# A change to a kernel

A Trainium2 kernel in raw Bass. Each change is traced through the code before it is run; then its result is given, and at the end why.

## The inputs

From the reference program:

~~~python
D_MODEL = 1024
BATCH = 1
SEQ = 1024
DEPTH = 1
N_META = 16
GRID_W = 64
BRANCH_W = D_MODEL // 2
D_MIX = 3 * BRANCH_W
NORM_EPS = 1e-6
NA_HD = 64
NA_HEADS = BRANCH_W // NA_HD
WIN_R = 8
WIN_C = 16
GLA_HEADS = 4
GLA_DV = BRANCH_W // GLA_HEADS
GLA_DK = GLA_DV // 2
GLA_KW = GLA_HEADS * GLA_DK
GLA_LR = 16
GLA_NORMALIZER = 16.0
GLA_CHUNK = 64
GLA_NORM_EPS = 1e-5
RW_N = 64
RW_HEADS = BRANCH_W // RW_N
RW_W_LORA = 64
RW_A_LORA = 64
RW_V_LORA = 32
RW_GN_EPS = 64e-5
CONV_W = 3
NA_COLS = 4 * BRANCH_W
GLA_COLS = 2 * GLA_KW + 2 * BRANCH_W + 2 * GLA_LR
RW_SHIFT_COLS = 3 * BRANCH_W + 2 * RW_W_LORA + 2 * RW_A_LORA
RW_COLS = RW_SHIFT_COLS + BRANCH_W
P_IN = NA_COLS + GLA_COLS + RW_COLS
_first_inputs = first_inputs
_narrow_inputs = first_inputs
DEPTH_2 = 2
N_MIXERS = 2
HEAD_DIM = 64
N_Q_HEADS = D_MODEL // HEAD_DIM
N_KV_HEADS = N_Q_HEADS // 4
GQA_GROUP = N_Q_HEADS // N_KV_HEADS
WINDOW = 128
BLOCK = 128
ROT_DIM = HEAD_DIM // 4
ROPE_THETA = 500000.0
def setup_inputs(seed=0):
    out = dict(first_inputs(seed))
    for name, value in second_inputs(seed + 1).items():
        if name != "x":
            out[name + "_2"] = value
    return out
def setup_inputs(seed=0):
    import zlib
    import numpy as np
    out = dict(_drawn_inputs(seed))
    spreads = {}
    factors = {'attn_sink_2': 64.0, 'lru_b_rgate_2': 55.421, 'lru_b_igate_2': 33.595}
    for name, (base, spread) in spreads.items():
        noise = np.random.default_rng([zlib.crc32(name.encode()), seed]).standard_normal(out[name].shape)
        drawn = base * np.exp(spread * noise) if base else spread * noise
        out[name] = __import__('jax').numpy.asarray(drawn.astype(out[name].dtype))
    for name, factor in factors.items():
        out[name] = (out[name] * factor).astype(out[name].dtype)
    return out
~~~

## The kernel

This version passes the check below. Parts that the changes do not touch are left out, as marked.

~~~python
from contextlib import ExitStack, contextmanager
import numpy as np
import concourse.bass as bass
from concourse import mybir
F32 = mybir.dt.float32
I32 = mybir.dt.int32
U32 = mybir.dt.uint32
ALU = mybir.AluOpType
ACT = mybir.ActivationFunctionType
AX = mybir.AxisListType
P = 128
D = 1024
KD = D // P
SEQ = 1024
# ... lines 15 to 19 left out
NT = SEQ // P
NC = SEQ // CH
# ... lines 22 to 28 left out
QUARTER = P // 4
# ... lines 30 to 37 left out
NE, FF, CAP = 16, 1024, 128
HALF_FF = FF // 2
SLABS = 24
# ... lines 41 to 43 left out
        self.sem, self.n = sem, 0
    def up(self, by=1):
        self.n += by
        return self.sem, by
    def now(self):
        return self.sem, self.n
# ... lines 50 to 65 left out
    def sem(self, name):
        t = Tally(self.ctx.enter_context(self.nc.semaphore(f"{name}_{self.number}")))
        self.tallies.append(t)
        return t
# ... lines 70 to 72 left out
        for first in [n for n in numbers if n - 1 not in numbers]:
# ... lines 74 to 83 left out
        st = Stage(k, sb, ctx)
        yield st
        st.restart()
def constants(k, sb):
    gp, done = k.nc.gpsimd, k.constants_done
# ... lines 89 to 96 left out
        gp.affine_select(out=ap, in_=ap, compare_op=ALU.is_ge, fill=0.0, base=base, pattern=[[col, cols]],
                         channel_multiplier=part).then_inc(*done.up())
# ... lines 99 to 111 left out
    k.first = [sb(f"first_block{i}", [P, KD, P], F32) for i in range(2)]
# ... lines 113 to 117 left out
    for q in range(4):
        at = slice(QUARTER * q, QUARTER * q + NE)
        gp.wait_ge(*done.now())
        gp.tensor_tensor(fold[:, :], fold[:, :], c["ident"][:, at], ALU.add).then_inc(*done.up())
    return c
def block_one_norm(k, c, ps, io, hnT, sb):
    nc = k.nc
    with stage(k, sb) as st:
# ... lines 126 to 130 left out
        g_in, zeroed, eps_set = st.sem("norm_g_in"), st.sem("hnT_zeroed"), st.sem("eps_set")
# ... lines 132 to 149 left out
        def scalar(ac):
            ac.preload_act_table_set("natural_log_exp_and_others")
            for i in range(n + 1):
                if i < n:
                    u, r = i % 4, rows[i]
                    ac.wait_ge(x_in[u].sem, 16 * (i // 4 + 1))
                    ac.activation(dump[u][0:r, :], xt[u][0:r, :], ACT.Square,
                                  accum_out=stat[u][0:r, 0:1]).then_inc(*squared.up())
                if i >= 1:
# ... lines 159 to 162 left out
                    ac.activation(stat[u][0:r, 0:1], stat[u][0:r, 0:1], ACT.Ln, bias=eps[0:r, :],
                                  scale=1.0 / D).then_inc(*logged.up())
# ... lines 165 to 199 left out
def project(pe, ps, w, src, spans, banks, out_rows=P):
# ... lines 201 to 215 left out
def attention_branch(k, c, ps, io, hnT, mix, sb):
    nc = k.nc
    with stage(k, sb) as st:
# ... lines 219 to 264 left out
        at = {}
# ... lines 266 to 539 left out
        def scalar(ac):
# ... lines 541 to 551 left out
            for t in range(steps + 2):
# ... lines 553 to 559 left out
                if t < steps:
                    fill_scalar(ac, t)
                    ac.wait_ge(maxed.sem, t + 1)
                    for i in (2 * t, 2 * t + 1):
                        w = LONG[item(i)[1]] * WIDE
                        ac.activation(s_sb[i % 6][:, 0:w], s_sb[i % 6][:, 0:w], ACT.Exp, bias=stat[t % 3][:, 1, i % 2:i % 2 + 1],
                                      accum_out=stat[t % 3][:, 2, i % 2:i % 2 + 1]).then_inc(*exped.up())
# ... lines 567 to 584 left out
        def vector(ve):
            scale = CH ** -0.5
# ... lines 587 to 636 left out
    for d, at in ((0, 0), (1, CH - 1)):
# ... lines 638 to 652 left out
def gla_branch(k, c, ps, io, hnT, mix, sb):
    nc = k.nc
    with stage(k, sb) as st:
# ... lines 656 to 659 left out
        gd, up = st.sb("gla_gd", [48, COLS]), st.sb("gla_up", [48, 2 * P])
# ... lines 661 to 667 left out
        S = [st.sb(f"gla_state{d}", [P, NC + 2, P]) for d in range(2)]
# ... lines 669 to 706 left out
        def tokens(ch):
# ... lines 708 to 946 left out
        def root_scalar(ac, p):
            for j in range(2):
                for h in range(2):
                    s = slice(512 * j, 512 * j + 512)
                    ready(ac, "sum", p, j, h)
                    ac.activation(tmp[h][:, s], bank("sum", p, j, h)[:, :], ACT.Ln, bias=eps[:, 0:1],
                                  scale=1.0 / P).then_inc(*done("sum", p, j, h))
# ... lines 954 to 1040 left out
        def decay_vector(ve, p, j):
            n, first = len(chunks_of(j)), chunks_of(j)[0]
            for d in range(2):
                at = (1, NC)[d] if j == 0 else first + 1 - 2 * d
# ... lines 1045 to 1138 left out
def rwkv_branch(k, c, ps, io, hnT, mix, sb):
    nc = k.nc
    with stage(k, sb) as st:
# ... lines 1142 to 1153 left out
        S, eps = st.sb("rw_state", [P, 2, CH]), st.sb("rw_eps", [P, 1])
# ... lines 1155 to 1443 left out
        def v_turn_tensor(pe, G):
            L = Lane(G)
            pe.wait_ge(a_copied.sem, G + 1)
            for i in range(L.n):
                for d in range(2):
                    at = CH * (L.first[d] + i)
# ... lines 1450 to 1627 left out
        def chain_tensor(pe, G, i):
# ... lines 1629 to 1636 left out
            at = (i, L.n - 1 - i)
# ... lines 1638 to 1775 left out
        def alpha_scalar(ac, p, d):
# ... lines 1777 to 1782 left out
            ac.activation(by_chunk(excl), KB[d][:, :, slot_b(d)], ACT.Identity, bias=vec["one_k_a"][:, col],
                          scale=vec["k_a"][:, col]).then_inc(*alpha_k.up())
# ... lines 1785 to 1828 left out
        def between_scalar(ac, p):
# ... lines 1830 to 1853 left out
            if new:
# ... lines 1855 to 1868 left out
                ac.activation(nrm[:, s0], nrm[:, s0], ACT.Exp, scale=-0.5).then_inc(*rooted.up())
# ... lines 1870 to 1930 left out
        def masks_vector(ve, G, d):
# ... lines 1932 to 1934 left out
            for h in range(2):
                ve.tensor_tensor(L.SC[:, d, h], L.bank[h][:, 0:L.n * P].rearrange("p (c t) -> p c t", t=P),
                                 mask[:, :].unsqueeze(1).broadcast_to([P, L.n, P]), ALU.mult).then_inc(*masked.up())
# ... lines 1938 to 1960 left out
        def qpd_vector(ve, G):
# ... lines 1962 to 1966 left out
            ve.tensor_tensor(L.part(5).rearrange("p (u t) -> p u t", t=CH),
                             L.bank[0][:, 0:2 * L.n * CH].rearrange("p (u t) -> p u t", t=CH),
                             eye[:, :].unsqueeze(1).broadcast_to([P, 2 * L.n, CH]), ALU.add).then_inc(*p_ready.up())
# ... lines 1970 to 1977 left out
        def chain_vector(ve, G, i):
# ... lines 1979 to 1983 left out
            at = (i, L.n - 1 - i)
# ... lines 1985 to 2198 left out
def block_one_out(k, ps, io, mix, X, sb):
    nc = k.nc
    with stage(k, sb) as st:
        BLOCKS, HALF_K, PAIRS = 12, 6, 4
        wt, first = st.sb("out_w", [P, BLOCKS, D]), st.sb("out_first", [P, BLOCKS, 4 * P])
# ... lines 2204 to 2245 left out
        bank = lambda p, name: ps[BANK[p][name]]
        left, right = slice(0, 512), slice(512, 1024)
        weight = lambda b, cols: w_first[:, cols] if b == 0 else wt[:, b, cols]
# ... lines 2249 to 2335 left out
        def vector(ve):
            def sum_weights():
                for j in range(HALF_K):
# ... lines 2339 to 2344 left out
                    ve.tensor_tensor(weight(j, right), weight(j, right), weight(j, left), ALU.subtract).then_inc(*w_summed.up())
                for j in range(HALF_K):
                    ve.wait_ge(w_in[HALF_K + j][1].sem, 16)
                    ve.wait_ge(w_summed.sem, w_summed_at(f"t1_{j}"))
                    ve.tensor_tensor(w_sum[:, 0, j, :], weight(HALF_K + j, right), weight(j, right),
                                     ALU.subtract).then_inc(*w_summed.up())
                for j in range(HALF_K):
                    ve.wait_ge(w_summed.sem, w_summed_at(f"t2_{j}"))
                    ve.tensor_tensor(w_sum[:, 1, j, :], w_sum[:, 0, j, :], weight(j, left), ALU.subtract).then_inc(*w_summed.up())
                for j in range(HALF_K):
                    ve.wait_ge(w_in[HALF_K + j][0].sem, 16)
                    ve.tensor_tensor(w_sum[:, 2, j, :], w_sum[:, 0, j, :], weight(HALF_K + j, left),
# ... lines 2357 to 2409 left out
        def scalar(ac):
# ... lines 2411 to 2415 left out
            def squares(t, ready):
                s = stat[t]
                for h, name in ready:
                    ac.wait_ge(joined.sem, joined_at(t // 2, name))
                    cols = slice(512 * h, 512 * h + 512)
                    ac.activation(dump[:, cols], h_rows[t % 4][:, cols], ACT.Square, accum_out=s[:, h:h + 1]).then_inc(*squared.up())
            def root(t):
                s = stat[t]
                ac.wait_ge(totalled.sem, t + 1)
                ac.activation(s[:, 2:3], s[:, 2:3], ACT.Ln, bias=eps[:, :], scale=1.0 / D).then_inc(*logged.up())
                ac.wait_ge(*logged.now())
                ac.activation(s[:, 3:4], s[:, 2:3], ACT.Exp, scale=-0.5).then_inc(*rooted.up())
# ... lines 2428 to 2453 left out
def transpose_x(nc, c, ps, X, xT, st, x_in=None):
# ... lines 2455 to 2458 left out
    def tensor(pe):
        for i in range(2 * NT):
# ... lines 2461 to 2465 left out
            for b in range(4):
                m = pe.transpose(ps[i % 8][:, b * P:b * P + P], X[:, t, (4 * h + b) * P:(4 * h + b + 1) * P],
                                 c["ident"][:, :])
# ... lines 2469 to 2483 left out
def windowed_attention(k, c, ps, io, X, mix, sb):
    nc = k.nc
    with stage(k, sb) as st:
# ... lines 2487 to 2533 left out
        bank = lambda p, name: ps[(made_at(p, name) - 1) % 4]
        first, second = slice(0, 512), slice(512, 1024)
# ... lines 2536 to 2546 left out
        def norm_step(i, after):
            t, j = (i - after - LAG) // 8, (i - after - LAG) % 8
# ... lines 2549 to 2554 left out
        def setup_gpsimd(gp):
# ... lines 2556 to 2558 left out
            for base, col, part in ((0, 1, -1), (2 * P, -1, 1)):
                gp.wait_ge(*g.now())
                gp.affine_select(out=mask[:, :], in_=mask[:, :], compare_op=ALU.is_ge, fill=NEG, base=base,
# ... lines 2562 to 2728 left out
        def join(ve, out, a, b, op=ALU.add):
            ve.tensor_tensor(out, a, b, op).then_inc(*joined.up())
        def join_raw(ve, s, a, b, op=ALU.add):
# ... lines 2732 to 2773 left out
        def tensor(pe):
            pe.wait_ge(rotated.sem, LATE)
            pe.wait_ge(vtaken.sem, NT)
            for i in range(STEPS):
# ... lines 2778 to 2802 left out
                if 2 <= i < n + 2:
                    u, qb, pair = items[i - 2]
                    for h in range(2):
                        pe.wait_ge(spread.sem, 2 * (i - 2) + h + 1)
                        for z in range(len(blocks_of(qb))):
                            x = pe.transpose(ps[2 * u + h][:, z * P:(z + 1) * P], s_sb[u][:, h, z * P:(z + 1) * P],
                                             c["ident"][:, :])
# ... lines 2810 to 2820 left out
        def scalar(ac):
            ac.preload_act_table_set("natural_log_exp_and_others")
            ac.wait_ge(g.sem, g.n)
            for i in range(STEPS):
# ... lines 2825 to 2830 left out
                if 1 <= i < n + 1:
# ... lines 2832 to 2835 left out
                    for h in range(2):
                        ac.activation(s_sb[u][:, h, 0:w], s_sb[u][:, h, 0:w], ACT.Exp, bias=stat[u][:, 2 + h:3 + h],
                                      accum_out=stat[u][:, 4 + h:5 + h]).then_inc(*exped.up())
# ... lines 2839 to 2845 left out
                if t is not None:
# ... lines 2847 to 2849 left out
                    ac.activation(y[(t + 1) % 2][:, :], y[t % 2][:, :], ACT.Square, bias=lst[:, 3:4],
                                  accum_out=lst[:, 4:5]).then_inc(*squared.up())
                    ac.wait_ge(*squared.now())
                    ac.activation(lst[:, 4:5], lst[:, 4:5], ACT.Ln, bias=lst[:, 7:8], scale=1.0 / D).then_inc(*l_chain.up())
                    ac.wait_ge(*l_chain.now())
                    ac.activation(lst[:, 5:6], lst[:, 4:5], ACT.Exp, scale=-0.5).then_inc(*rooted.up())
                t = norm_step(i, 3)
                if t is not None and t < NT - 1:
                    ac.wait_ge(shifted.sem, t + 1)
                    ac.activation(y[t % 2][:, :], y[t % 2][:, :], ACT.Identity, bias=lst[:, 6:7],
                                  scale=lst[:, 5:6]).then_inc(*normed.up())
        def vector(ve):
            ve.wait_ge(g.sem, g.n)
            ve.wait_ge(rotated.sem, LATE)
            for i in range(STEPS):
# ... lines 2865 to 2888 left out
                if out_step(i) and out_step(i)[2] == 6:
# ... lines 2890 to 2896 left out
                    ve.scalar_tensor_tensor(y[t % 2][:, s], X[:, t, s], ALPHA, ps[6 + half][:, :], ALU.mult, ALU.add,
                                            accum_out=lst[:, half:half + 1]).then_inc(*out_taken.up())
# ... lines 2899 to 2921 left out
        def gpsimd(gp):
            def set_sink(i):
                u, qb, pair = items[i]
                head = 8 * (pair // 4) + pair % 4
                gp.tensor_copy(s_sb[u][:, :, width(qb):width(qb) + 1],
                               sink[:, head:head + 5:4].unsqueeze(2)).then_inc(*sunk.up())
# ... lines 2928 to 2954 left out
def lru(k, c, ps, io, X, mix, sb):
    nc = k.nc
    with stage(k, sb) as st:
# ... lines 2958 to 2972 left out
        small_in, zeroed, series, grown = st.sem("l_small_in"), st.sem("l_zeroed"), st.sem("l_series"), st.sem("l_series_exp")
        w_in, wg_in, wo_in, ln_in = [st.sem(f"l_w_in{i}") for i in range(3)], st.sem("l_wg_in"), st.sem("l_wo_in"), st.sem("ln_in")
        projected, raw_copied, convolved, gated_in, gates = (st.sem(n) for n in (
            "projected", "raw_copied", "convolved", "gates_in", "gates"))
        logged, scaled_in, decayed, tanhed, moved, united, rooted, first, scanned = (st.sem(n) for n in (
            "logged", "scaled_in", "decayed", "tanhed", "moved", "united", "rooted", "first", "scanned"))
# ... lines 2979 to 2989 left out
        def setup_gpsimd(gp):
            gp.memset(raw[:, :, :], 0.0).then_inc(*zeroed.up())
            gp.wait_ge(*zeroed.now())
            gp.memset(eps[:, :], LN_EPS).then_inc(*zeroed.up())
        def setup_scalar(ac):
            ac.wait_ge(series.sem, 1)
            ac.activation(sm[0][:, :, :], sm[0][:, :, :], ACT.Exp).then_inc(*grown.up())
            ac.wait_ge(zeroed.sem, 2)
# ... lines 2998 to 3048 left out
        def tensor(pe):
            def blocks(n, kind):
                for x in range(2):
                    m = 4 * n + 2 * kind + x
                    pe.wait_ge(w_in[m % 3].sem, 16 * (m // 3 + 1))
                    if kind == 0 and n and x == 0:
                        pe.wait_ge(gates.sem, 16 * n)
# ... lines 3056 to 3059 left out
            def gate_products(n):
# ... lines 3061 to 3063 left out
                for u, (x, z) in enumerate(lanes):
                    for q in range(2):
                        for j, (col, w) in enumerate(HALVES):
                            s = 2 * (2 * u + q) + j
                            if s >= 4:
                                pe.wait_ge(gates.sem, 16 * n + s - 3)
# ... lines 3070 to 3077 left out
            pe.wait_ge(gates.sem, 64)
# ... lines 3079 to 3096 left out
        def scalar(ac):
# ... lines 3098 to 3109 left out
            def gelu_sigmoid(n):
                for x in range(2):
                    for j, (col, w) in enumerate(HALVES):
                        s = slice(col, col + w)
                        ac.wait_ge(gpoly.sem, 2 * (4 * n + 2 * x + j + 1))
                        ac.activation(gT[:, 2 * n + x, s], gT[:, 2 * n + x, s], ACT.Sigmoid,
                                      scale=2 * (2 / np.pi) ** 0.5).then_inc(*gsig.up())
            def gate_sigmoids(n):
                for u, (x, z) in enumerate(lanes):
# ... lines 3119 to 3121 left out
                    for q, dst in enumerate((rr, ii)):
                        for j, (col, w) in enumerate(HALVES):
                            s = 2 * (2 * u + q) + j
                            ac.wait_ge(gated_in.sem, 16 * n + s + 1)
                            ac.activation(dst[u][:, col:col + w], ps[s % 4][:, :], ACT.Sigmoid,
                                          bias=bg[:, q, z, 2 * n + x:2 * n + x + 1]).then_inc(*gates.up())
# ... lines 3128 to 3136 left out
            def roots(n):
                for u in range(4):
                    ac.wait_ge(united.sem, 4 * n + u + 1)
                    ac.activation(rr[u][:, :], rr[u][:, :], ACT.Sqrt, scale=-1.0).then_inc(*rooted.up())
# ... lines 3141 to 3148 left out
            for t in range(NT):
                s = lst[t % 2]
                ac.wait_ge(meaned.sem, t + 1)
                ac.activation(sq[:, :], y[t % 2], ACT.Square, bias=s[:, 3:4], accum_out=s[:, 4:5]).then_inc(*squared.up())
                ac.wait_ge(*squared.now())
                ac.activation(s[:, 4:5], s[:, 4:5], ACT.Ln, bias=eps[:, :], scale=1.0 / D).then_inc(*l_chain.up())
                ac.wait_ge(*l_chain.now())
                ac.activation(s[:, 5:6], s[:, 4:5], ACT.Exp, scale=-0.5).then_inc(*rstd.up())
        def vector(ve):
# ... lines 3158 to 3183 left out
            for n in range(N):
# ... lines 3185 to 3187 left out
                for u, (x, z) in enumerate(lanes):
                    ve.wait_ge(gates.sem, 16 * n + 4 * (u + 1))
# ... lines 3190 to 3197 left out
                for u, (x, z) in enumerate(lanes):
                    at = 0 if z == 0 else SEQ - 1
                    back = slice(0, SEQ) if z == 0 else slice(SEQ - 1, None, -1)
                    ve.wait_ge(rooted.sem, 4 * n + u + 1)
                    ve.memset(rr[u][:, at:at + 1], 1.0).then_inc(*first.up())
# ... lines 3203 to 3211 left out
            for t in range(NT):
# ... lines 3213 to 3217 left out
                for h in range(2):
                    cols = slice(512 * h, 512 * h + 512)
                    ve.scalar_tensor_tensor(y[t % 2][:, cols], X[:, t, cols], ALPHA, ps[2 * (t % 4) + h][:, :], ALU.mult,
                                            ALU.add, accum_out=s[:, h:h + 1]).then_inc(*out_taken.up())
# ... lines 3222 to 3247 left out
def moe(k, c, ps, io, layer, X, rows, out, sb):
    nc = k.nc
    with stage(k, sb) as st:
# ... lines 3251 to 3256 left out
        affT, top = st.sb("m_aff", [NE, SEQ]), st.sb("m_top", [NE, CAP])
        at, atf = st.sb("m_top_at", [NE, CAP], U32), st.sb("m_top_at_float", [NE, CAP])
        gates, tokens = st.sb("m_gates", [P, NE]), st.sb("m_tokens", [P, NE], I32)
        stat, aff = [st.sb(f"m_st{i}", [P, 6]) for i in range(NT)], st.sb("m_aff_tiles", [P, NT, NE + 1])
        SLOTS, FAST = 4 + NT, 2
        places, counts = st.sb("m_places", [P, P]), [st.sb(f"m_counts{x}", [P, NT, SLOTS]) for x in range(FAST)]
        row0 = st.sb("m_row", [P, SEQ])
        rank, junk, chosen = st.sb("m_rank", [P, FAST, NT]), [st.sb(f"m_junk{i}", [P, 512]) for i in range(4)], st.sb("m_chosen", [P, NT, P])
        landed = [st.sem(f"slab_landed{i}") for i in range(SLABS + 4)]
        rows_out, taken, brought, row_in = (st.sem(n) for n in ("rows_out", "logits_taken", "logits_turned", "row_in"))
        turned, even, odd, logits, maxed, exped, inverted, affed, aff_turned, aff_taken = (st.sem(n) for n in (
            "turned", "even_copied", "odd_copied", "logits", "maxed", "exped", "inverted", "affed", "aff_turned", "aff_taken"))
        topped, top_turned, picked = st.sem("topped"), st.sem("top_turned"), st.sem("picked")
# ... lines 3270 to 3277 stand in the diff
            "used", "sigmoid", "acted", "h_turned", "h_even", "h_odd", "y_even", "y_odd"))
        ln_in, y_in, total = st.sem("ln_in"), [st.sem(f"y_in{t}") for t in range(NT)], [st.sem(f"total{i}") for i in range(2)]
        mean, squared, varied, rooted, scaled, stored, out_done = (st.sem(n) for n in (
# ... lines 3281 to 3287 left out
        SEVEN = range(3, NE - 1)
# ... lines 3289 to 3316 left out
        first_kept, u2, u3, c22 = junk
        c21, c12 = row0[:, 0:512], row0[:, 512:1024]
        place = lambda e, i: SLABS + i if e in SEVEN and e % 2 == 0 and i < 4 else i
        slot = lambda e, i: (second[:, i, :, :] if place(e, i) >= SLABS else ring[:, i, :, :])
        quarter = lambda e, q, j: slot(e, 4 * q + j).rearrange("p x c -> p (x c)")
        t2 = lambda j: X[:, j, :]
        t3 = lambda j: X[:, half_rows + j, :]
        def landed_at(e, i):
            at = place(e, i)
            return landed[at].sem, 16 * sum(place(x, i) == at for x in range(e + 1))
        def slab(e, i):
            if e in SEVEN and i < 16:
                down, right = ((0, 0), (0, 1), (1, 1), (1, 0))[i // 4]
                at = (half_rows * down + i % 4) * P
                w = io["moe_w_gate_up_2"][layer][e][at:at + P, FF * right:FF * right + FF]
# ... lines 3332 to 3338 left out
        def sync(sp):
            def load(e, i):
                sp.dma_start(slot(e, i), slab(e, i)).then_inc(*landed[place(e, i)].up(16))
# ... lines 3342 to 3373 left out
        def spread_bank(x, t):
            return ps[2 + t // 4][:, t % 4 * P:t % 4 * P + P] if x else ps[6 + t % 2][:, 0:P]
        def spread_tensor(pe, x, t):
            pe.transpose(spread_bank(x, t), aff[:, t, x:x + 1].broadcast_to([P, P]), c["ident"][:, :]).then_inc(*spread[x].up())
        def list_tensor(pe, x, bank):
            for t in range(NT):
                pe.wait_ge(marked[x].sem, t + 1)
                m = pe.matmul(bank[:, 0:NE + 1], chosen[:, t, :], aff[:, t, :], start=t == 0, stop=t == NT - 1)
            m.then_inc(*listed[x].up())
        def tensor(pe):
            pe.matmul(ps[7][:, 0:P], c["ones"][:, :], c["before"][:, :]).then_inc(*placed.up())
            for k in range(NT + 2):
# ... lines 3386 to 3396 left out
                if k < NT:
# ... lines 3398 to 3400 left out
                    for b in range(KD):
                        m = pe.transpose(ps[2 * u + b // 4][:, (b % 4) * P:(b % 4) * P + P], X[:, k, b * P:(b + 1) * P],
                                         c["ident"][:, :])
# ... lines 3404 to 3409 left out
                if k >= 2:
                    u = (k - 2) % 3
                    pe.wait_ge(affed.sem, k - 1)
                    if k == 2:
                        pe.wait_ge(places_in.sem, 1)
                    elif k >= 4:
# ... lines 3416 to 3426 stand in the diff
                    m = pe.transpose(ps[4 + b // 4][:, (b % 4) * P:(b % 4) * P + P], xg[:, b * P:(b + 1) * P],
                                     c["ident"][:, :])
                m.then_inc(*x_turned.up())
            def turn_hidden(e, h):
                pe.wait_ge(acted.sem, 4 * e + 2 * h + 2)
                for b in range(4 * h, 4 * h + 4):
                    m = pe.transpose(ps[4 + b // 2 % 2][:, (2 * h + b % 2) * P:(2 * h + b % 2) * P + P],
                                     hid[:, b * P:(b + 1) * P], c["ident"][:, :])
                m.then_inc(*h_turned.up())
            def multiply(e, i, lhsT, banks):
                pe.wait_ge(*landed_at(e, i))
                for j in range(2):
                    m = pe.matmul(banks[j][:, :], lhsT[:, (i % 8) * P:(i % 8 + 1) * P], ring[:, i, j, :], start=i % 8 == 0,
                                  stop=i % 8 == KD - 1)
# ... lines 3441 to 3448 stand in the diff
                        m = pe.matmul(bank[tok[half], :], tokens_(j), weights(j)[:, 512 * half:512 * half + 512],
                                      start=j == 0, stop=j == 3)
# ... lines 3451 to 3455 left out
            def weight(e, q):
# ... lines 3457 to 3460 left out
            def first_product(e):
# ... lines 3462 to 3466 left out
                product(first_bank(e), x_quarter(e, 0, 0), weight(e, 0)).then_inc(*made.up())
            def five_products(e):
# ... lines 3469 to 3472 left out
                product(ps[3], summed(3), weight(e, 2)).then_inc(*made.up())
# ... lines 3474 to 3476 left out
                product(first_bank(e), summed(0), weight(e, 1)).then_inc(*made.up())
# ... lines 3478 to 3481 left out
                product(first_bank(e), x_quarter(e, 0, 1), weight(e, 3)).then_inc(*made.up())
# ... lines 3483 to 3486 left out
            def turn_half(e, i):
                pe.wait_ge((y_even, y_odd)[i].sem, e)
                pe.wait_ge(acted.sem, 4 * e + 2 * i + 2)
                for b in range(4):
                    m = pe.transpose(ps[6 + i][:, b * P:(b + 1) * P], hid[:, 512 * i + b * P:512 * i + (b + 1) * P],
                                     c["ident"][:, :])
# ... lines 3493 to 3502 left out
            def eight_products(e):
# ... lines 3504 to 3508 left out
                for d in range(KD):
                    if d == 5:
                        turn_hidden(e, 0)
                    if e == 0 and d == 0:
                        pe.wait_ge(counted.sem, COUNTS[1])
                    if e == 0 and d == 4:
# ... lines 3515 to 3520 stand in the diff
                        first_product(e)
                    five_products(e)
                    if e == SEVEN[0]:
                        turn_tokens(e + 1)
# ... lines 3525 to 3528 left out
                    if e + 2 < NE:
                        pe.wait_ge(x_even.sem, e + 2)
                        pe.wait_ge(x_odd.sem, e + 2)
                        turn_tokens(e + 2)
# ... lines 3533 to 3538 stand in the diff
                    pe.wait_ge(y_even.sem, e)
                    pe.wait_ge(y_odd.sem, e)
                else:
                    pe.wait_ge(ranked[0].sem, 1)
                    pe.wait_ge(picked.sem, 4)
                for d in range(KD):
                    if d == 3 and e not in SEVEN:
                        turn_hidden(e, 1)
# ... lines 3547 to 3559 stand in the diff
            ac.wait_ge(placed.sem, 1)
            ac.activation(places[:, :], ps[7][:, 0:P], ACT.Copy).then_inc(*places_in.up())
            for k in range(NT + 2):
# ... lines 3563 to 3568 left out
                if 1 <= k <= NT:
                    u = (k - 1) % 3
                    ac.wait_ge(maxed.sem, 2 * k)
                    ac.activation(aff[:, k - 1, 0:NE], ps[2 * u + 1][:, 0:NE], ACT.Exp, bias=stat[u][:, 1:2],
                                  accum_out=stat[u][:, 2:3]).then_inc(*exped.up())
                if k >= 2:
                    t = k - 2
                    ac.wait_ge(spread[0].sem, t + 1)
                    ac.activation(row0[:, t * P:t * P + P], spread_bank(0, t), ACT.Copy).then_inc(*row_in.up())
                if k < NT:
# ... lines 3579 to 3584 stand in the diff
                    if t >= 2:
                        ac.wait_ge(y_out[t % 2].sem, 16 * (t // 2))
                    ac.activation(x, X[:, t, :], ACT.Copy, scale=ALPHA).then_inc(*grown.up())
# ... lines 3588 to 3611 left out
            def copy_hidden(e, h):
                ac.wait_ge(h_turned.sem, 2 * e + h + 1)
                ac.activation(hs[:, 512 * h:512 * h + 256], ps[4][:, 256 * h:256 * h + 256], ACT.Copy).then_inc(*h_even.up())
            def row_sum(t):
                if not DVE_SUM(t):
# ... lines 3617 to 3619 left out
                    ac.activation(junk_row[0], row(t), ACT.Copy, accum_out=stat[t][:, 3:4]).then_inc(*total[0].up())
            def row_root(t):
                s = stat[t]
                ac.wait_ge(mean.sem, t + 1)
                ac.activation(junk_row[1], row(t), ACT.Square, bias=s[:, 0:1], accum_out=s[:, 1:2]).then_inc(*squared.up())
                ac.wait_ge(*squared.now())
# ... lines 3626 to 3632 stand in the diff
                    sigmoid_half(e, 0)
                    if e == SEVEN[0]:
                        copy_tokens(e + 1)
# ... lines 3636 to 3642 left out
                else:
                    for h in range(2):
                        sigmoid(e, h)
                        copy_hidden(e, h)
# ... lines 3647 to 3652 left out
                ac.wait_ge(picked.sem, 2 * min(e + 1, FAST + 1))
                ac.activation(ys[:, 0:512], ps[6][:, :], ACT.Copy, scale=gates[:, e:e + 1]).then_inc(*y_even.up())
                if e in SEVEN:
                    ac.activation(ys[:, 512:], ps[7][:, :], ACT.Copy, scale=gates[:, e:e + 1]).then_inc(*y_odd.up())
# ... lines 3657 to 3666 left out
            copy_hidden(e, 0)
# ... lines 3668 to 3673 left out
            copy_hidden(e, 1)
# ... lines 3675 to 3678 left out
            ac.wait_ge(last_chain.sem, 2)
            ac.activation(junk_row[1], xg[:, :], ACT.Square, bias=lst[:, 3:4], accum_out=lst[:, 4:5]).then_inc(*last_squared.up())
            ac.wait_ge(*last_squared.now())
# ... lines 3682 to 3709 stand in the diff
            for t in range(NT):
                if x:
                    ve.wait_ge(listed[x - 1].sem, 1)
                ve.tensor_scalar(chosen[:, t, :], places[:, :], rank[:, x, t:t + 1], None, ALU.is_equal).then_inc(*marked[x].up())
        def pick_vector(ve, x, bank):
            ve.wait_ge(listed[x].sem, 1)
            ve.tensor_scalar(tokens[:, x:x + 1], bank[:, NE:NE + 1], 0.25, None, ALU.add).then_inc(*picked.up())
            ve.tensor_copy(gates[:, x:x + 1], bank[:, x:x + 1]).then_inc(*picked.up())
        def vector(ve):
            ve.tensor_reduce(aff[:, 0, NE:], c["after"][:, :], AX.X, ALU.add).then_inc(*numbered.up())
# ... lines 3720 to 3726 stand in the diff
                    ve.wait_ge(brought.sem, k)
                    ve.tensor_reduce(stat[u][:, 0:1], ps[2 * u + 1][:, 0:NE], AX.X, ALU.max).then_inc(*maxed.up())
                    ve.wait_ge(*maxed.now())
# ... lines 3730 to 3733 left out
                    ve.tensor_scalar(aff[:, k - 1, 0:NE], aff[:, k - 1, 0:NE], stat[u][:, 3:4], None, ALU.mult).then_inc(*affed.up())
                if k >= 2:
                    t = k - 2
# ... lines 3737 to 3753 stand in the diff
                ve.wait_ge(*(topped if i else aff_taken).now())
                ve.max(top[:, s], affT[:, :]).then_inc(*topped.up())
                ve.wait_ge(*topped.now())
                ve.max_index(at[:, s], top[:, s], affT[:, :]).then_inc(*topped.up())
                if i < CAP // 8 - 1:
                    ve.match_replace(affT[:, :], top[:, s], affT[:, :], -1.0).then_inc(*topped.up())
            def rounds(first, last):
                for i in range(first, last):
                    round_of_eight(i)
# ... lines 3763 to 3826 left out
            def act(e, h):
                s = slice(HALF_FF * h, HALF_FF * h + HALF_FF)
                ve.wait_ge(sig.sem, 2 * e + h + 1)
                ve.tensor_tensor(hid[:, s], hid[:, s], ps[2 * h][:, :], ALU.mult).then_inc(*acted.up())
                ve.wait_ge(*acted.now())
                ve.tensor_tensor(hid[:, s], hid[:, s], ps[2 * h + 1][:, :], ALU.mult).then_inc(*acted.up())
            def copy_hidden(e, h):
                ve.wait_ge(h_turned.sem, 2 * e + h + 1)
                ve.tensor_copy(hs[:, 512 * h + 256:512 * h + 512], ps[5][:, 256 * h:256 * h + 256]).then_inc(*h_odd.up())
            def scale_out(e):
# ... lines 3837 to 3841 left out
                ve.wait_ge(picked.sem, 2 * min(e + 1, FAST + 1))
                ve.tensor_scalar(ys[:, 512:], ps[7][:, :], gates[:, e:e + 1], None, ALU.mult).then_inc(*y_odd.up())
            rounds(0, 4)
            act(0, 0)
            rounds(4, 5)
            pick_vector(ve, 1, ps[7])
            copy_hidden(0, 0)
            rounds(5, 6)
            act(0, 1)
            rounds(6, 7)
            copy_hidden(0, 1)
            rounds(7, 8)
            copy_tokens(1)
            rounds(8, 10)
            scale_out(0)
            rounds(10, 12)
# ... lines 3858 to 3872 stand in the diff
                for h in range(2):
                    act(e, h)
                    copy_hidden(e, h)
# ... lines 3876 to 3884 left out
            def centre(t):
                s = stat[t]
                if DVE_SUM(t):
                    ve.wait_ge(y_in[t].sem, 16)
                    ve.tensor_reduce(s[:, 3:4], row(t), AX.X, ALU.add).then_inc(*total[1].up())
# ... lines 3890 to 3894 left out
                ve.scalar_tensor_tensor(X[:, t, :], row(t), s[:, 0:1], g, ALU.add, ALU.mult).then_inc(*scaled.up())
# ... lines 3896 to 3907 left out
            copy_hidden(e, 0)
# ... lines 3909 to 3914 left out
            copy_hidden(e, 1)
# ... lines 3916 to 3922 left out
            for h in range(2):
                s = slice(512 * h, 512 * h + 512)
                ve.scalar_tensor_tensor(xg[:, s], ps[6 + h][:, :], gates[:, e:e + 1], xg[:, s], ALU.mult, ALU.add,
                                        accum_out=lst[:, h:h + 1]).then_inc(*last_added.up())
# ... lines 3927 to 3937 left out
        def gpsimd(gp):
            def gather(e):
                gp.indirect_dma_start(xg[:, :], None, x_rows[:, :], bass.IndirectOffsetOnAxis(
                    ap=tokens[:, e:e + 1], axis=0)).then_inc(*gathered.up(16))
            def sum_tokens(e):
# ... lines 3943 to 3952 left out
                gp.tensor_tensor(x_sum(2), x_sum(0), a11, ALU.subtract).then_inc(*x_summed.up())
                gp.wait_ge(x_summed.sem, x_summed_at(e, "s2"))
# ... lines 3955 to 3960 stand in the diff
            for e in range(NE - 1):
                if e < SEVEN[0]:
                    gp.wait_ge(x_turned.sem, e + 1)
                    gp.wait_ge(picked.sem, 2 * min(e + 2, FAST + 1))
# ... lines 3965 to 3981 left out
                gp.indirect_dma_start(y_rows[:, :], bass.IndirectOffsetOnAxis(ap=tokens[:, e:e + 1], axis=0), ys[:, :],
# ... lines 3983 to 3985 left out
            gp.indirect_dma_start(xg[:, :], None, y_rows[:, :], bass.IndirectOffsetOnAxis(
                ap=tokens[:, NE - 1:NE], axis=0)).then_inc(*gathered.up(16))
            gp.wait_ge(last_done.sem, 1)
            gp.wait_ge(out_done.sem, 16 * NT)
            gp.indirect_dma_start(dst[:, :], bass.IndirectOffsetOnAxis(ap=tokens[:, NE - 1:NE], axis=0), ys[:, :],
                                  None).then_inc(*scattered.up(16))
            gp.wait_ge(*scattered.now())
        row = lambda i: ring[:, i, :, :].rearrange("p x c -> p (x c)")
# ... lines 3994 to 3996 left out
        def norm_sync(sp):
            sp.wait_ge(scattered.sem, 16 * (NE - 1))
            for t in range(NT):
                sp.wait_ge(used.sem, used_at(NE - 1, t + 1))
                sp.dma_start(row(t), y_rows[t * P:(t + 1) * P, :]).then_inc(*y_in[t].up(16))
# ... lines 4002 to 4036 left out
        ps = [ctx.enter_context(nc.psum_tensor(f"bank{i}", [P, 512], F32)) for i in range(8)]
# ... lines 4038 to 4061 left out
def rope_tables():
# ... lines 4063 to 4065 left out
    cos, sin, turn = np.ones((P, SEQ), np.float32), np.zeros((P, SEQ), np.float32), np.zeros((P, P), np.float32)
    for h in (0, 64):
        for i in range(rot // 2):
            for at in (h + i, h + i + rot // 2):
                cos[at], sin[at] = np.cos(angle[i]), np.sin(angle[i])
# ... lines 4071 to 4094 left out
~~~

## The check

Each version is built for the chip and then run in the instruction-level simulator with its race detector on. The run must end, and the outputs must be finite and agree with the reference within bounds. A version can fail by a data race, a semaphore race, a deadlock, NaN or inf, wrong values, a read of memory that it has not written, or a refusal by the build. The simulator fills memory that was never written with NaN and refuses most reads of bytes that still belong to an earlier tile.

## Change 1, to the kernel above

~~~diff
--- before.py
+++ after.py
@@ -3270,8 +3270,10 @@
         zeroed, numbered, placed, places_in = (st.sem(n) for n in ("zeroed", "numbered", "places", "places_in"))
         spread, ranked, marked, listed = ([st.sem(f"{n}{x}") for x in range(FAST)] for n in (
             "spread", "ranked", "marked", "listed"))
-        counted, first_counts = st.sem("counted"), sum((t > 0) + (t > 4) + 2 + t for t in range(NT))
-        COUNTS = (first_counts, first_counts + 36)
+        counted, columns, columns_in, first_counts = st.sem("counted"), st.sem("columns_added"), st.sem("columns_in"), sum(
+            (t > 0) + (t > 4) + 2 for t in range(NT))
+        before_at = lambda x, t: first_counts * x + sum((i > 0) + (i > 4) + 2 for i in range(t)) + (t > 0) + (t > 4)
+        COUNTS = (first_counts, 2 * first_counts)
         gathered, scattered = k.swaps[layer]
         x_turned, x_even, x_odd = (st.sem(n) for n in ("x_turned", "x_even", "x_odd"))
         used, sig, acted, h_turned, h_even, h_odd, y_even, y_odd = (st.sem(n) for n in (
@@ -3416,11 +3418,16 @@
                         pe.wait_ge(row_in.sem, k - 3)
                     spread_tensor(pe, 0, k - 2)
                     pe.transpose(ps[2 * u][0:NE, 0:P], aff[:, k - 2, 0:NE], c["ident"][:, :]).then_inc(*aff_turned.up())
+                if k >= 4:
+                    columns_tensor(pe, 0, k - 3)
+            columns_tensor(pe, 0, NT - 1)
             pe.wait_ge(aff_taken.sem, NT)
             for t in range(NT):
                 spread_tensor(pe, 1, t)
             list_tensor(pe, 0, ps[4])
             pe.wait_ge(picked.sem, 2)
+            for t in range(1, NT - 2):
+                columns_tensor(pe, 1, t)
             def turn_tokens(e):
                 pe.wait_ge(gathered.sem, 16 * (e + 1))
                 for b in range(KD):
@@ -3441,8 +3448,8 @@
                 m.then_inc(*used.up())
             def turn_top():
                 pe.wait_ge(topped.sem, 3 * CAP // 8)
-                pe.transpose(ps[2][:, 0:NE], atf[:, :], c["ident"][0:NE, 0:NE])
-                pe.transpose(ps[2][:, NE:2 * NE], top[:, :], c["ident"][0:NE, 0:NE]).then_inc(*top_turned.up())
+                pe.transpose(ps[0][:, 0:NE], atf[:, :], c["ident"][0:NE, 0:NE])
+                pe.transpose(ps[0][:, NE:2 * NE], top[:, :], c["ident"][0:NE, 0:NE]).then_inc(*top_turned.up())
             def product(bank, tokens_, weights):
                 for j in range(4):
                     for half in range(2):
@@ -3515,6 +3522,8 @@
                         list_tensor(pe, 1, ps[7])
                     multiply(e, 8 + d, xs, ps[2:4])
             turn_tokens(0)
+            columns_tensor(pe, 1, NT - 2)
+            columns_tensor(pe, 1, NT - 1)
             for e in range(NE):
                 if e in SEVEN:
                     if e == SEVEN[0]:
@@ -3533,6 +3542,8 @@
                     pe.wait_ge(h_even.sem, 2 * e + 2)
                 else:
                     eight_products(e)
+                    if e == FAST - 1:
+                        turn_top()
                     pe.wait_ge(h_even.sem, 2 * e + 1)
                     pe.wait_ge(h_odd.sem, odd_at(e, 0))
                 if e:
@@ -3547,13 +3558,9 @@
                     if d == 4 and e not in SEVEN:
                         pe.wait_ge(h_even.sem, 2 * e + 2)
                         pe.wait_ge(h_odd.sem, odd_at(e, 1))
-                    if d == 5 and e == FAST - 1:
-                        turn_top()
-                    if d == 6 and e < SEVEN[0] and e != FAST - 1:
+                    if d == 6 and e < SEVEN[0]:
                         turn_tokens(e + 1)
                     multiply(e, 16 + d, hs, ps[6:8])
-                if e == FAST - 1:
-                    turn_tokens(e + 1)
         def scalar(ac):
             ac.dma_start(x_rows.rearrange("(t p) d -> p t d", p=P), X[:, :, :]).then_inc(*rows_out.up(16))
             ac.wait_ge(eps_set.sem, 1)
@@ -3579,6 +3586,10 @@
                     u = k % 3
                     ac.wait_ge(logits.sem, k + 1)
                     ac.activation(raw[u][:, :], ps[2 * u][:, 0:P], ACT.Copy).then_inc(*taken.up())
+                if k >= 5:
+                    take_columns_scalar(ac, 0, k - 4)
+            for t in range(NT - 2, NT):
+                take_columns_scalar(ac, 0, t)
             def scaled_rows():
                 for t in range(NT):
                     x = (spare[2][:, :, :].rearrange("p k t -> p (k t)"), ys[:, :])[t % 2]
@@ -3626,7 +3637,11 @@
                 ac.activation(s[:, 1:2], s[:, 1:2], ACT.Ln, bias=eps[:, :], scale=1.0 / D).then_inc(*varied.up())
                 ac.wait_ge(*varied.now())
                 ac.activation(s[:, 2:3], s[:, 1:2], ACT.Exp, scale=-0.5).then_inc(*rooted.up())
+            for t in range(1, NT - 2):
+                take_columns_scalar(ac, 1, t)
             copy_tokens(0)
+            for t in range(NT - 2, NT):
+                take_columns_scalar(ac, 1, t)
             scaled_rows()
             for e in range(NE - 1):
                 if e in SEVEN:
@@ -3682,28 +3697,43 @@
             ac.activation(lst[:, 4:5], lst[:, 4:5], ACT.Ln, bias=eps[:, :], scale=1.0 / D).then_inc(*last_rooted.up())
             ac.wait_ge(*last_rooted.now())
             ac.activation(lst[:, 5:6], lst[:, 4:5], ACT.Exp, scale=-0.5).then_inc(*last_rooted.up())
-        def count_vector(ve, x, t, first, last, op, weight, slot):
-            n = last - first
-            if counted.n >= 4:
-                ve.wait_ge(counted.sem, counted.n - 3)
-            row = ps[2 + first // 4][:, first % 4 * P:first % 4 * P + n * P] if x else row0[:, first * P:last * P]
-            ve.scalar_tensor_tensor(junk[counted.n % 4][:, 0:n * P].rearrange("p (k j) -> p k j", j=P),
-                                    row.rearrange("p (k j) -> p k j", j=P), aff[:, t, x:x + 1],
-                                    weight[:, :].unsqueeze(1).broadcast_to([P, n, P]), op, ALU.mult,
-                                    accum_out=counts[x][:, t, slot:slot + 1]).then_inc(*counted.up())
-        def count_own_vector(ve, x, t):
-            count_vector(ve, x, t, t, t + 1, ALU.is_gt, c["ones"], 2)
-            count_vector(ve, x, t, t, t + 1, ALU.is_equal, c["after"], 3)
-        def count_before_vector(ve, x, t):
+        def before_junk(t, i):
+            return junk[2 * (t % 2) + i]
+        def count_pairs_vector(ve, x, t):
+            if t > 2:
+                ve.wait_ge(columns.sem, (NT - 1) * x + t - 2)
             for i, (first, last) in enumerate(((0, min(t, 4)), (4, t))):
                 if first < last:
-                    count_vector(ve, x, t, first, last, ALU.is_ge, c["ones"], i)
-        def count_behind_vector(ve, x, t):
-            for i, (first, last) in enumerate(((t + 1, 4), (max(t + 1, 4), NT))):
-                if first < last:
-                    count_vector(ve, x, t, first, last, ALU.is_gt, c["ones"], 4 + i)
+                    n = last - first
+                    row = ps[2 + first // 4][:, 0:n * P] if x else row0[:, first * P:last * P]
+                    ve.scalar_tensor_tensor(before_junk(t, i)[:, 0:n * P].rearrange("p (k j) -> p k j", j=P),
+                                            row.rearrange("p (k j) -> p k j", j=P), aff[:, t, x:x + 1],
+                                            c["ones"][:, :].unsqueeze(1).broadcast_to([P, n, P]), ALU.is_ge, ALU.mult,
+                                            accum_out=counts[x][:, t, i:i + 1]).then_inc(*counted.up())
+            row = spread_bank(1, t) if x else row0[:, t * P:(t + 1) * P]
+            for i, (op, weight) in enumerate(((ALU.is_gt, c["ones"]), (ALU.is_equal, c["after"]))):
+                if t:
+                    ve.wait_ge(counted.sem, before_at(x, t - 1) + i + 1)
+                ve.scalar_tensor_tensor(junk[2 * i + 1][:, 3 * P:4 * P], row, aff[:, t, x:x + 1],
+                                        weight[:, :], op, ALU.mult,
+                                        accum_out=counts[x][:, t, 2 + i:3 + i]).then_inc(*counted.up())
+        def column_bank(x, t):
+            at = P * (2 + x) + 2 * NT * t
+            return ps[6 if x else 6 + t % 2][:, at:at + 2 * t]
+        def columns_tensor(pe, x, t):
+            pe.wait_ge(counted.sem, before_at(x, t))
+            for i in range(t):
+                m = pe.matmul(column_bank(x, t)[:, 2 * i:2 * i + 2], before_junk(t, i // 4)[:, i % 4 * P:i % 4 * P + P],
+                              c["ones"][:, 0:2])
+            m.then_inc(*columns.up())
+        def take_columns_scalar(ac, x, t):
+            ac.wait_ge(zeroed.sem, FAST * NT)
+            ac.wait_ge(columns.sem, (NT - 1) * x + t)
+            ac.activation(counts[x][:, 0:t, 4 + t:5 + t], column_bank(x, t).rearrange("p (t k) -> p t k", k=2)[:, :, 0:1],
+                          ACT.Copy, scale=-1.0).then_inc(*columns_in.up())
         def choose_vector(ve, x):
             ve.wait_ge(counted.sem, COUNTS[x])
+            ve.wait_ge(columns_in.sem, (NT - 1) * (x + 1))
             ve.tensor_reduce(rank[:, x, :], counts[x][:, :, :], AX.X, ALU.add).then_inc(*ranked[x].up())
             ve.wait_ge(*ranked[x].now())
             ve.wait_ge(places_in.sem, 1)
@@ -3720,7 +3750,7 @@
             ve.wait_ge(*numbered.now())
             for t in range(1, NT):
                 ve.tensor_scalar(aff[:, t, NE:], aff[:, 0, NE:], float(P * t), None, ALU.add).then_inc(*numbered.up())
-            ve.wait_ge(zeroed.sem, FAST)
+            ve.wait_ge(zeroed.sem, FAST * NT)
             for k in range(NT + 2):
                 if 1 <= k <= NT:
                     u = (k - 1) % 3
@@ -3737,17 +3767,12 @@
                     ve.wait_ge(aff_turned.sem, t + 1)
                     ve.tensor_copy(affT[:, t * P:t * P + P], ps[2 * (t % 3)][0:NE, 0:P]).then_inc(*aff_taken.up())
                     ve.wait_ge(row_in.sem, t + 1)
-                    count_before_vector(ve, 0, t)
-                    count_own_vector(ve, 0, t)
-                    for i in range(t):
-                        count_vector(ve, 0, i, t, t + 1, ALU.is_gt, c["ones"], 4 + t)
+                    count_pairs_vector(ve, 0, t)
             choose_vector(ve, 0)
             pick_vector(ve, 0, ps[4])
             ve.wait_ge(spread[1].sem, NT)
             for t in range(NT):
-                count_before_vector(ve, 1, t)
-                count_own_vector(ve, 1, t)
-                count_behind_vector(ve, 1, t)
+                count_pairs_vector(ve, 1, t)
             choose_vector(ve, 1)
             def round_of_eight(i):
                 s = slice(8 * i, 8 * i + 8)
@@ -3858,15 +3883,14 @@
             act(1, 0)
             rounds(12, 14)
             copy_hidden(1, 0)
-            rounds(14, 15)
-            act(1, 1)
-            rounds(15, 16)
-            copy_hidden(1, 1)
+            rounds(14, 16)
             ve.wait_ge(*topped.now())
             ve.tensor_copy(atf[:, :], at[:, :]).then_inc(*topped.up())
             ve.wait_ge(top_turned.sem, 1)
-            ve.tensor_copy(tokens[:, FAST:], ps[2][:, FAST:NE]).then_inc(*picked.up())
-            ve.tensor_copy(gates[:, FAST:], ps[2][:, NE + FAST:2 * NE]).then_inc(*picked.up())
+            ve.tensor_copy(tokens[:, FAST:], ps[0][:, FAST:NE]).then_inc(*picked.up())
+            ve.tensor_copy(gates[:, FAST:], ps[0][:, NE + FAST:2 * NE]).then_inc(*picked.up())
+            act(1, 1)
+            copy_hidden(1, 1)
             copy_tokens(2)
             scale_out(1)
             for e in range(FAST, SEVEN[0]):
@@ -3955,6 +3979,9 @@
                 gp.tensor_tensor(x_sum(3), a12, x_sum(2), ALU.subtract).then_inc(*x_summed.up())
             for x in range(FAST):
                 gp.memset(counts[x][:, :, :], 0.0).then_inc(*zeroed.up())
+                gp.wait_ge(*zeroed.now())
+                for t in range(NT - 1):
+                    gp.memset(counts[x][:, t, 4:5], float(P * (NT - 1 - t))).then_inc(*zeroed.up())
             gp.wait_ge(rows_out.sem, 16)
             gp.wait_ge(picked.sem, 2)
             gather(0)
~~~

### Trace

1. The diff, in order.
 - Semaphores `columns` and `columns_in`, `before_at`, and new `COUNTS`.
 - PE: `columns_tensor(pe, 0, k - 3)` in the routing loop, t = 7 after it, x = 1 t = 1..5 after `picked` 2, t = 6, 7 after `turn_tokens(0)`.
 - `turn_top` moves from ps[2] to ps[0] and runs after `eight_products(1)`; `turn_tokens(2)` goes to d == 6.
 - ACT: `take_columns_scalar` reads banks 6 and 7 and writes `counts`.
 - DVE: `count_pairs_vector` replaces three counters; the `zeroed` wait becomes 16; the e = 1 tail is reordered.
 - gpsimd: constants go into slot 4 of `counts`.

2. Constants. Per x, sum of (t>0)+(t>4)+2 is 7+3+16 = 26, so `COUNTS` is (26, 52). `before_at(0,1)` = 2+1 = 3: two own counts of t = 0, then one is_ge. `before_at(0,5)` = 2+4·3+2 = 16, both is_ge instructions of t = 5. This matches the issue order in `count_pairs_vector`.

3. Is the arithmetic the same? Element (a, key) of the junk block is 1 where row key >= a. Column sums give the number of a in tile t not above the key; 128 minus that is the old is_gt count. For tile i the constant is 128·(7−i), and slots 5..11 receive negated sums for t > i. Slot 4 is never a column slot, and tile 7 correctly keeps 0. All values are small exact integers. Closed by `float(P * (NT - 1 - t))` and `scale=-1.0`.

4. `zeroed`: one full memset, a wait, and seven constants make 8 per x, 16 in all, equal to `FAST * NT`. ACT and DVE both wait for 16 before writing `counts`; their slots are disjoint.

5. Are junk blocks overwritten early? t = 4..7 fills `junk[0]` or `junk[2]` with up to 512 columns; the second group fills at most 384 columns of `junk[1]` or `junk[3]`. Own counts use columns 384:512 of `junk[1]` and `junk[3]`, so there is no overlap. At t = 3, `columns` >= 1 frees t = 1; at t = 7, >= 5 frees t = 5. For x = 1, t = 1 and 2 have no wait, but `choose_vector(ve, 0)` has already waited for `columns_in` 7, after every x = 0 matmul. Own writes wait for `before_at(x, t - 1) + i + 1`. Closed.

6. Deadlock? For x = 1, t = 7 needs `columns` >= 12, supplied by `columns_tensor(pe, 1, 5)` before `turn_tokens(0)`. `choose_vector(ve, 1)` needs `columns_in` 14; ACT reaches its last takes after `copy_tokens(0)`, which follows PE's `turn_tokens(0)`; the gather needs `rows_out` 16 and `picked` 2. No cycle is visible in the printed lines.

7. The new tail. `turn_hidden(1, 0)` needs `acted` 6, from `act(1, 0)` before the last rounds. `topped` 48 is 16·3−1+1. ps[0] was last read by `act(1, 0)`, earlier on DVE than the copy that makes 48. PE then waits for first-half copies already issued; DVE takes `picked` 6 and does `act(1, 1)`, releasing `turn_hidden(1, 1)` at d == 3. `gather(2)` needs `picked` 6, so d == 6 can proceed. `eight_products(2)` reuses ps[0] after that gather. Closed.

8. Ranges and operands. x = 0, t = 7: start 256+112 = 368, end 382. x = 1, t = 7: start 496, end 510, inside 512 columns. The matmul writes PSUM, ACT reads it, and gpsimd touches only SBUF. Both take operands are [P, t, 1].

9. Bank sharing for x = 0: can PE write a bank while ACT reads it? Tiles t and t−2 share bank `6 + t % 2`. `columns_tensor(0, t)` waits on `counted`, whose DVE instruction waits on `row_in` t+1 and `columns` t−2. The latter says PE finished t−2, not that ACT read it. At PE trip k = 8, `columns_tensor(0, 5)` writes bank 7. ACT's `take_columns_scalar(ac, 0, 3)` reads bank 7 at its trip 7, after the `row_in` of t = 5 and after the eighth `taken`. The printed dependencies reach those two instructions but not the take. Earlier trips may be ordered through the `logits` work of the same trip, whose exact waits are left out. The same shape recurs for t = 6 against take 4 and t = 7 against take 5.

10. x = 1 is plainer: every tile uses ps[6], since the expression is `ps[6 if x else 6 + t % 2]`. After `columns_tensor(pe, 1, 1)` raises `columns` to 8, ACT may start reading ps[6] columns 400:402. PE's next instruction waits only for `counted` >= `before_at(1, 2)`, then writes ps[6] columns 416:420. For t = 2 the DVE count waits on no `columns` value. Does any wait bind PE's t = 2 to ACT's take of t = 1? `columns_in` is waited on only in `choose_vector`, at 7 and 14. Nothing orders the pair. The Trainium skill's PSUM page states that a TensorE write and a ScalarE read of one bank and quadrant collide even at disjoint columns, and says to guard by bank rather than by address.

11. Does timing avoid it? Between the two PE groups DVE runs two own counts and one larger count, while the take is one short ACT instruction, so real overlap is unlikely in this stretch. That spacing is a duration, not an order. `columns_tensor(pe, 1, 6)` and `(1, 7)` beside the take of t = 6 depend on the gather's arrival in the same way.

12. Weighing. Arithmetic, waits for reuse, the moved tail and the initialisation close. The remaining fault is unordered PE writes and ACT reads in one bank, most plainly ps[6] for x = 1, present on every schedule as a missing order. The forecast is a race reported as a PSUM bank conflict; what lowers confidence is that the bytes are disjoint and the durations favour separation.

Verdict before the run: it fails with a data race (chance of passing: 44 in 100).

### Result

The version failed with a data race.

~~~text
PsumBankConflict: PSUM bank conflict (core 0): PE WRITE(bank7) and the earlier Activation READ(bank7) both use PSUM bank 7, partitions 0-31, and nothing orders them: the earlier instruction is Activation instruction #1494 and engine PE is only synchronized with Activation instructions through #1493.
Prior Instruction I-24599 : ACT Activation wait:S[columns_added_10]>=1 out=[dt.float32@m_counts0_10_set+5:[[96, 128], [1, 1]]] in=[dt.float32@bank7_set+272:[[512, 128], [1, 1]], 0, -1, 0] func=ActivationFunctionType.Copy  update:S[columns_in_10]++1
Current Instruction I-22443 :  PE Matmult wait:S[counted_10]>=9 out=[dt.float32@bank7_set+304:[[512, 128], [1, 2]]] in=[dt.float32@ones_set:[[128, 128], [1, 2]], dt.float32@m_junk2_10_set:[[512, 128], [1, 128]]] start_tensor_calc=True stop_tensor_calc=True tile_size=(128, 128) tile_position=(0, 0) 
~~~

## Trying a fix

Steps 9 and 10 found it. `counted` >= 9 and `bank7` offset 304 mark `columns_tensor(pe, 0, 3)`; offset 272 is `take_columns_scalar(ac, 0, 1)`. PE must wait on `columns_in`: value t - 2 for x = 0, NT + t - 2 for the shared ps[6] of x = 1.

~~~diff
--- before.py
+++ after.py
@@ -3723,4 +3723,7 @@
         def columns_tensor(pe, x, t):
             pe.wait_ge(counted.sem, before_at(x, t))
+            free = (t - 2, NT + t - 2)[x]
+            if free > 0:
+                pe.wait_ge(columns_in.sem, free)
             for i in range(t):
                 m = pe.matmul(column_bank(x, t)[:, 2 * i:2 * i + 2], before_junk(t, i // 4)[:, i % 4 * P:i % 4 * P + P],
~~~

Every column write now follows ACT's last take from its bank, and a later spread transpose into that bank follows by PE order. The x = 0 takes stand one ACT trip earlier, and the take of (1, 6) needs only `turn_tokens(0)` and `columns` 13, so no cycle appears. The risks are left-out waits and a second fault in the reordered tail, whose printed waits close. Chance of passing: 84 in 100.

The patched version passed the check.

The pass confirms that the order from ACT's takes to PE's later column writes closes the fault. The x = 1 wait was not run alone, and the patched version was not run on a chip. The patch cures the fault and gives up PE running ahead of those takes. The forecast's "needs only" is false: `take_columns_scalar` also waits for `zeroed`, and what `copy_tokens(0)` waits for is left out.

## Why change 1 failed

The rule is in the message and in the Trainium skill's PSUM page: two engines on one bank and quadrant must be ordered, even at disjoint columns. Before the change no column results went into banks 6 and 7, and `spread_tensor` was held by `pe.wait_ge(row_in.sem, k - 3)`, a semaphore that ACT's copy raises.

A chip is exposed too: the page says overlapping accesses raise `PSUM_COLLISION` and corrupt reads. Whether this pair overlaps in time there is not run.

The trace in hindsight. Step 9 decided it: `columns` "says PE finished t−2, not that ACT read it". Its pairs were later ones (tile 5 against take 3); the run named tile 3 (PE trip 6) against take 1 (ACT trip 5). Its hedge, "Earlier trips may be ordered through the `logits` work of the same trip", rested on left-out waits and is settled against it: trip 6 has logits and is still unordered. Step 10's x = 1 fault in `ps[6]` is real in the code and was not reached by the failing run; the patched version does not have it. Step 11's "real overlap is unlikely" is a timing guess, not run.

To carry over. When a change packs PE results of successive tiles into one PSUM bank that ACT drains, check that PE's next write to that bank in the same quadrant is ordered after the drain, by a wait on the drain's semaphore or through other waits that lead back to it, or else that the drain is ordered after that write; a semaphore raised by PE's own earlier write does not show the read is done, and disjoint columns do not excuse it.
